# A change to a kernel

A Trainium2 kernel in raw Bass. Each change is traced through the code before it is run; then its result is given, and at the end why.

## The inputs

From the reference program:

~~~python
D_MODEL = 1024
BATCH = 1
SEQ = 1024
DEPTH = 1
DEC_BATCH = 1
DEC_SEQ = 256
PAST_LEN = 128
N_META = 16
HEAD_DIM = 64
N_HEADS = 8
N_KV_HEADS = 2
Q_PER_KV = N_HEADS // N_KV_HEADS
ATTN_W = N_HEADS * HEAD_DIM
KV_W = N_KV_HEADS * HEAD_DIM
REC_W = D_MODEL // 2
REC_BLOCKS = 8
REC_BW = REC_W // REC_BLOCKS
MIX_W = ATTN_W + REC_W
IN_COLS = ATTN_W + 2 * KV_W + 2 * REC_W
CONV_W = 4
CONV_LEFT = 2
RG_C = 8.0
WINDOW = 128
ATTN_BLK = 128
ROT_DIM = HEAD_DIM // 4
ROPE_THETA = 500000.0
N_GROUPS = 4
EXP_PER_GROUP = 8
N_EXPERTS = N_GROUPS * EXP_PER_GROUP
TOP_K = 2
D_EXPERT = D_MODEL // 2
MOE_BLK = 256
EPS = 1e-6
kernel_name = 'hymba_rglru_swa_hier_moe_encoder'
~~~

The reference program's inputs, by name, type and shape:

~~~text
x_prompt: float32 [1, 1024, 1024]
x_sample: float32 [1, 256, 1024]
meta_tokens: float32 [16, 1024]
ln_mix_g: float32 [1, 1024]
w_in: float32 [1, 1024, 1792]
conv_w: float32 [1, 4, 512]
conv_b: float32 [1, 512]
w_rgate_fwd: float32 [1, 8, 64, 64]
b_rgate_fwd: float32 [1, 512]
w_igate_fwd: float32 [1, 8, 64, 64]
b_igate_fwd: float32 [1, 512]
lam_fwd: float32 [1, 512]
w_rgate_bwd: float32 [1, 8, 64, 64]
b_rgate_bwd: float32 [1, 512]
w_igate_bwd: float32 [1, 8, 64, 64]
b_igate_bwd: float32 [1, 512]
lam_bwd: float32 [1, 512]
attn_sink: float32 [1, 8]
g_attn_out: float32 [1, 512]
g_rec_out: float32 [1, 512]
w_out: float32 [1, 1024, 1024]
ln_ffn_g: float32 [1, 1024]
w_router_grp: float32 [1, 1024, 4]
b_router_grp: float32 [1, 4]
w_router_exp: float32 [1, 1024, 32]
b_router_exp: float32 [1, 32]
w_exp_gate: float32 [1, 32, 1024, 512]
w_exp_up: float32 [1, 32, 1024, 512]
w_exp_down: float32 [1, 32, 512, 1024]
ln_final_g: float32 [1024]
~~~

## The kernel

This version passes the check below. Parts that the changes do not touch are left out, as marked.

~~~python
import math
from contextlib import ExitStack
import numpy as np
import concourse.bass as bass
from concourse import mybir
F32 = mybir.dt.float32
F32R = mybir.dt.float32r
I32 = mybir.dt.int32
U32 = mybir.dt.uint32
ALU = mybir.AluOpType
ACT = mybir.ActivationFunctionType
AX = mybir.AxisListType
P = 128
D = 1024
META = 16
SEQS = (1024, 256)
REAL = sum(SEQS)
NB = REAL // P
COLS = META + REAL
KD = D // P
HEADS = 8
HD = 64
ATTN = HEADS * HD
REC = 512
FT = REC // P
# ... lines 26 to 28 left out
BANK = 512
EXP = 32
# ... lines 31 to 35 left out
RING = 2
# ... lines 37 to 49 left out
ROWS = REAL + P
ROUT = 40
# ... lines 52 to 57 left out
        self.nc, self.at, self.next, self.end = nc, at, start, start + size
    def take(self, name, shape, dt=F32):
        tensor = self.nc.alloc_sbuf_tensor_at(name, shape, dt, offset=self.next)
        self.at[name] = self.next
# ... lines 62 to 64 left out
def encoder(nc, a, out):
    top = ExitStack()
    with top:
        def sem(name):
            return top.enter_context(nc.semaphore(name))
        def dram(name, shape, dt):
            return nc.dram_tensor(name, shape, dt, kind="Internal").ap()
# ... lines 72 to 78 stand in the diff
            return top.enter_context(nc.sbuf_tensor(name, shape, dt))
        counts = keep("counts", [P, EXP])
        iota_e = keep("iota_e", [P, EXP])
        ident = keep("ident", [P, P])
        eps_t = keep("eps_t", [P, 1])
        with ExitStack() as mixer:
            at = {}
            def mk(name, shape, dt=F32):
                at[name] = -(-nc.sbuf_base // 32) * 32
                return mixer.enter_context(nc.sbuf_tensor(name, shape, dt))
            mk.at = at
            feat = mk("feat", [P, 2 * FT, COLS])
            k_pre = mk("k_pre", [P, COLS])
# ... lines 92 to 104 stand in the diff
            table, table_in = planned["table"], planned["table_in"]
            recycled = sem("recycled")
            last = mix(nc, mixer, sem, block, at, ps, a, projected, cleared_later, recycled, q_pre, rec, k_dram, v_tok, v_small, ident, eps_t, iota_e,
# ... lines 108 to 115 stand in the diff
    xr = sb("xr", [P, FT, XRW])
    h_hi = sb("h_hi", [P, KD, COLS], F32R)
    h_lo = sb("h_lo", [P, KD, COLS], F32R)
    w_raw = [sb(f"w_raw{s}", [P, KD, P]) for s in range(RING)]
    w_hi = [sb(f"w_hi{s}", [P, KD, P], F32R) for s in range(RING)]
    w_lo = [sb(f"w_lo{s}", [P, KD, P], F32R) for s in range(RING)]
    r_g = sb("r_g", [P, RW])
    i_g = sb("i_g", [P, RW])
    t_g = sb("t_g", [P, RW])
    a_g = sb("a_g", [P, RW])
    h_g = sb("h_g", [P, RW])
    xn = [r_g[:, 0:D], i_g[:, 0:D]]
    x_in = [t_g[:, 0:D], h_g[:, 0:D]]
    zeros = a_g[:, 0:D]
# ... lines 130 to 140 left out
    ssq = [sb(f"ssq{s}", [P, 1]) for s in range(RING)]
# ... lines 142 to 153 left out
    fill_dma = sem("fill_dma")
    eps_set = sem("eps_set")
    squared = sem("squared")
# ... lines 157 to 159 left out
    x_turned = sem("x_turned")
# ... lines 161 to 181 left out
    summed = sem("summed")
    gelu_done = sem("gelu_done")
    rec_done = sem("rec_done")
    k_tables_in = lasting_sem("k_tables_in")
    k_alt_cleared = sem("k_alt_cleared")
    k_swapped = lasting_sem("k_swapped")
# ... lines 188 to 192 left out
    k_stored = lasting_sem("k_stored")
# ... lines 194 to 198 left out
    def rows(t):
# ... lines 200 to 209 left out
    def _(sp):
        sp.dma_start(ident[:, :], a["ident"]).then_inc(consts_in, 16)
        sp.dma_start(g_bc, a["ln_mix_g"][0].partition_broadcast(P)).then_inc(consts_in, 16)
        def load_x(t, s):
            sp.wait_ge(xn_done, free(t))
            src = a["meta"] if isinstance(t, int) and t == 0 else a["x"][bass.ds(t * P - P, P), :]
            sp.dma_start(x_in[s][0:rows(t), :], src).then_inc(x_arrived[s], 16)
# ... lines 217 to 222 left out
        sp.dma_start(list_dram.rearrange("(p c) o -> p (c o)", p=P), spare).then_inc(fill_dma, 16)
        sp.dma_start(h2_dram[REAL:ROWS, :], zeros).then_inc(fill_dma, 16)
# ... lines 225 to 227 left out
        load_x(NB, 0)
        def load_w(f, s):
            sp.wait_ge(w_lo_done, free(f))
            sp.dma_start(w_raw[s][:, :, :], a["w_in"][bass.ds(f, 1), :, :, :].rearrange("o p k c -> p (o k) c")
                         ).then_inc(w_arrived[s], 16)
# ... lines 233 to 240 stand in the diff
                         ).then_inc(gates_in, 16)
        with sp.Fori(0, FT - 1) as k:
            load_gates(k)
            load_w(2 * k + XT + 2, 0)
            load_w(2 * k + XT + 3, 1)
        load_gates(FT - 1)
    @block.gpsimd
    def _(pool):
        pool.memset(zeros, 0.0).then_inc(fills, 1)
        pool.iota(iota_e[:, :], pattern=[[1, EXP]], base=0, channel_multiplier=0,
# ... lines 251 to 255 left out
        pool.wait_ge(x_turned, done(NB))
# ... lines 257 to 259 left out
        for at in (META, META + P + REAL):
# ... lines 261 to 264 left out
        for own, other in ROTATED:
            pool.dma_start(k_alt[own:own + TURN, :], k_pre[other:other + TURN, :]).then_inc(k_swapped, 16)
        pool.wait_ge(v_turned, 1)
        for at in (0, (NB + 1) * P):
            pool.memset(v_tok[:, at:at + P], 0.0).then_inc(v_padded, 1)
# ... lines 270 to 277 left out
    def _(act):
# ... lines 279 to 284 left out
        def norm(t, s, round_):
            n = rows(t)
            act.wait_ge(x_arrived[s], 16 * (round_ + 1))
            act.wait_ge(x_turned, free(t))
            act.activation(xn[s][0:n, :], x_in[s][0:n, :], ACT.Square, accum_out=ssq[s][0:n, :]).then_inc(squared, 1)
            act.wait_ge(squared, t + 1)
            act.activation(rms[s][0:n, :], ssq[s][0:n, :], ACT.Sqrt, bias=eps_t[0:n, :], scale=1.0 / D).then_inc(rms_done, 1)
        def hi(t, s):
            n = rows(t)
            act.wait_ge(x_turned, done(t))
            act.activation(h_hi[:, :, bass.ds(col(t), n)],
                           tr[s].rearrange("p b (k c) -> p (b k) c", c=P)[:, :, 0:n], ACT.Copy).then_inc(h_hi_done, 1)
        def split_w(f, s, round_):
# ... lines 298 to 302 left out
            act.activation(w_hi[s][:, :, :], w_raw[s][:, :, :], ACT.Copy).then_inc(w_hi_done, 1)
        def evacuate(f, s, c, put):
            act.wait_ge(proj_done, NCH * f + c + 1 + 2 * NCH)
            put(ps[:, (NCH * s + c) % 2, :], c).then_inc(proj_out, 1)
# ... lines 307 to 338 left out
        for c in range(NCH):
            for f, dst in enumerate((k_pre, v_pre)):
                n = 2 * c + f
                act.wait_ge(proj_done, n + 1 + 2 * NCH)
                act.activation(dst[:, c * CH:(c + 1) * CH], ps[:, FIRST_BANKS[c][f], 0:CH], ACT.Copy).then_inc(proj_out, 1)
                if n >= 2 * NCH - 2:
                    split_w(f + 2, f, 1)
        for ft in range(FT):
# ... lines 347 to 351 left out
            if ft == 0:
                act.wait_ge(k_summed, 1)
                act.wait_ge(k_sin_done, 1)
                act.activation(k_hi[:, :], k_cos, ACT.Copy).then_inc(k_hi_done, 1)
                act.wait_ge(v_turned, 1)
                act.activation(v_tok[:, P:(NB + 1) * P], ps[:, 2:5, :].rearrange("p b c -> p (b c)")[:, 0:REAL], ACT.Copy
# ... lines 358 to 364 stand in the diff
            act.activation(one(feat, k, 0, COLS), one(feat, k, 0, COLS), ACT.Gelu_apprx_tanh).then_inc(gelu_done, 1)
        def put_feat(k, d):
            return put_flat(lambda c: one(feat, 2 * k + d, c * CH, (c + 1) * CH))
        def recur(k, d, last=False):
            n, f = 2 * k + d, 2 * k + XT + d
            put = put_feat(k, d)
            if not last:
# ... lines 372 to 381 left out
            if d == 0:
                act.wait_ge(summed, k + 1)
# ... lines 384 to 386 left out
            act.activation(r_g[:, :], a_g[:, :], ACT.Square).then_inc(ta_done, 1)
# ... lines 388 to 400 left out
    def last_outputs(act):
        f = FTILES - 1
        act.wait_ge(proj_done, NCH * f + 3 + 2 * NCH)
        act.activation(feat[:, 2 * FT - 1, 2 * CH:3 * CH], ps[:, (NCH + 2) % 2, 0:CH], ACT.Copy).then_inc(proj_out, 1)
        act.wait_ge(proj_out, NCH * (XT + FT) + 2)
        act.activation(feat[:, FT - 1, :], feat[:, FT - 1, :], ACT.Gelu_apprx_tanh).then_inc(gelu_done, 1)
# ... lines 407 to 411 left out
    def scan(dve, k, d):
# ... lines 413 to 415 left out
        if d == 0:
            dve.wait_ge(rec_done, 2 * k + 2)
            dve.tensor_tensor_scan(h_g[:, :], a_g[:, :], i_g[:, :], 0.0, ALU.mult, ALU.add).then_inc(scanned, 1)
        else:
            dve.tensor_tensor_scan(t_g[:, ::-1], a_g[:, ::-1], i_g[:, ::-1], 0.0, ALU.mult,
                                   ALU.add).then_inc(scanned, 1)
    def recurrent(dve, k):
        dve.wait_ge(scanned, 2 * k + 3)
        dve.tensor_tensor(h_g[:, :], h_g[:, :], t_g[:, :], ALU.add).then_inc(summed, 1)
        dve.wait_ge(summed, k + 2)
        dve.wait_ge(gelu_done, k + 1)
        for lo_, hi_, at in ((META, T0, META), (OFF1 + META, RW, T0)):
# ... lines 428 to 430 left out
    def _(dve):
        dve.memset(eps_t[:, :], EPS).then_inc(eps_set, 1)
# ... lines 433 to 437 left out
        dve.sem_inc(summed, 1)
        dve.sem_inc(conv_done, 1)
        dve.sem_inc(rec_done, 2)
        def norm(t, s):
            n = rows(t)
            dve.wait_ge(rms_done, t + 1)
            dve.reciprocal(rstd[s][0:n, :], rms[s][0:n, :]).then_inc(rstd_done, 1)
            dve.wait_ge(rstd_done, t + 1)
            dve.scalar_tensor_tensor(out=xn[s][0:n, :], in0=x_in[s][0:n, :], scalar=rstd[s][0:n, :],
                                     in1=g_bc[0:n, :], op0=ALU.mult, op1=ALU.mult).then_inc(xn_done, 1)
        def lo(t, s):
# ... lines 449 to 451 left out
            dve.tensor_tensor(h_lo[:, :, dst], tr[s].rearrange("p b (k c) -> p (b k) c", c=P)[:, :, 0:n],
                              h_hi[:, :, dst].bitcast(F32), ALU.subtract).then_inc(h_lo_done, 1)
        def split_w(f, s):
            dve.wait_ge(w_hi_done, done(f))
            dve.tensor_tensor(w_lo[s][:, :, :], w_raw[s][:, :, :], w_hi[s][:, :, :].bitcast(F32),
                              ALU.subtract).then_inc(w_lo_done, 1)
# ... lines 458 to 494 left out
        def convolve(ft):
# ... lines 496 to 498 left out
            dve.tensor_scalar(conv, src[0], vec(ft, 0), vec(ft, 4), ALU.mult, ALU.add).then_inc(conv_step, 1)
            for j in range(1, 4):
                dve.wait_ge(conv_step, 3 * ft + j)
                dve.scalar_tensor_tensor(out=conv if j < 3 else one(xr, ft, 0, RW), in0=src[j], scalar=vec(ft, j),
                                         in1=conv, op0=ALU.mult, op1=ALU.add).then_inc(conv_step if j < 3 else conv_done, 1)
# ... lines 504 to 507 left out
        dve.tensor_tensor(k_cos, k_pre[:, :], k_cos, ALU.mult).then_inc(k_cos_done, 1)
# ... lines 509 to 512 left out
        dve.tensor_tensor(k_cos, k_cos, k_sin, ALU.add).then_inc(k_summed, 1)
        for ft in range(FT):
            if ft < FT - 1:
                split_w(X0 + ft + 2, ft % 2)
            if ft == 0:
                dve.wait_ge(k_summed, 1)
                dve.wait_ge(k_hi_done, 1)
                dve.tensor_tensor(k_lo[:, :], k_cos, k_hi[:, :].bitcast(F32), ALU.subtract).then_inc(k_lo_done, 1)
            convolve(ft)
        dve.wait_ge(conv_done, FT + 1)
        def decayed(k, d, last=False):
# ... lines 524 to 529 left out
            dve.scalar_tensor_tensor(out=t_g[:, :], in0=r_g[:, :], scalar=1.0, in1=t_g[:, :],
                                     op0=ALU.add, op1=ALU.mult).then_inc(v_done, 1)
# ... lines 532 to 544 left out
    def _(pe):
        pe.sem_inc(x_turned, RING)
# ... lines 547 to 549 left out
        def turn(t, s):
# ... lines 551 to 556 left out
            mm.then_inc(x_turned, 1)
# ... lines 558 to 612 left out
def mix(nc, ctx, sem, block, at, ps, a, projected, cleared_later, recycled, q_pre, rec, k_dram, v_tok, v_small, ident, eps_t, iota_e, counts,
# ... lines 614 to 672 left out
    junk = nc.alloc_sbuf_tensor_at("junk", [P, ATTN], F32, offset=at["a_lo"])
# ... lines 674 to 681 left out
    xh = [weights.take(f"xh{s}", [P, D]) for s in range(RING)]
    g_ffn = weights.take("g_ffn", [P, D])
    u = weights.take("u", [P, D])
    router = weights.take("router", [P, KD, ROUT])
    before = weights.take("before_sb", [P, P])
# ... lines 687 to 707 left out
    ps_x = ps[:, 7, :]
    waited = sem("m_waited")
# ... lines 710 to 781 left out
    CHUNK = 4 * FE
    q_at, scans_at = at["feat"] + FT * COLS * 4, at["r_g"]
    places = dict(w_gate=(q_at, q_at + CHUNK * 4), w_up=(scans_at, scans_at + CHUNK * 4),
                  w_down=(scans_at + 2 * CHUNK * 4, at["k_win00"]))
# ... lines 786 to 960 left out
    def _(pe):
# ... lines 962 to 992 left out
        def times_v(t):
# ... lines 994 to 1000 left out
            for h in range(HEADS):
                pe.wait_ge(pt_out, HEADS * t + h + 3)
                for j in range(3):
                    last = h == HEADS - 1 and j == 2
# ... lines 1005 to 1052 left out
        def step(t, b1, b2, s):
# ... lines 1054 to 1061 left out
            last = t is None and b1 is None
# ... lines 1063 to 1096 left out
    def _(act):
        def exponentials(t, heads):
# ... lines 1099 to 1101 left out
            for h in heads:
                act.activation(probs[:, h, :], probs[:, h, :], ACT.Exp, bias=nmax[:, h:h + 1],
                               accum_out=rowsum[:, h:h + 1]).then_inc(exp_done, 1)
# ... lines 1105 to 1174 left out
        def step(t, b1, b2, s):
            last = t is None and b1 is None
# ... lines 1177 to 1211 left out
    def _(dve):
# ... lines 1213 to 1219 left out
        def rope_q(t, s):
# ... lines 1221 to 1226 left out
            dve.tensor_tensor(q_sin[:, :].rearrange("p (h c) -> p h c", c=P), q_alt[:, :].rearrange("p (h c) -> p h c", c=P),
                              sin[s][:, :].unsqueeze(1).to_broadcast([P, 4, P]), ALU.mult).then_inc(q_sin_done, 1)
            dve.wait_ge(q_sin_done, t + 1)
            dve.wait_ge(q_cos_done, t + 1)
            dve.tensor_tensor(q_cos[:, :], q_cos[:, :], q_sin[:, :], ALU.add).then_inc(q_summed, 1)
        def rec_split(t):
            dve.wait_ge(r_hi_done, t + 1)
            dve.tensor_tensor(r_lo[:, :, :], rec[:, :, bass.ds(t * P, P)], r_hi[:, :, :].bitcast(F32),
                              ALU.subtract).then_inc(r_lo_done, 1)
        def rec_sum(t):
# ... lines 1237 to 1239 left out
            dve.tensor_reduce(r_sum[:, :], r_sq.rearrange("p k c -> p c k"), AX.X, ALU.add).then_inc(r_sum_done, 1)
# ... lines 1241 to 1244 left out
        def wo_split(ns):
            for n in ns:
                k = WO_ORDER[n]
                dve.wait_ge(wo_hi_done, n + 1)
                dve.scalar_tensor_tensor(out=w_lo[:, k, :], in0=wo_raw[n % 4][:, :], scalar=g_out[:, k:k + 1],
                                         in1=w_hi[:, k, :].bitcast(F32), op0=ALU.mult, op1=ALU.subtract).then_inc(wo_lo_done, 1)
# ... lines 1251 to 1256 left out
        def softmax_max(t, s, heads):
            for h in heads:
# ... lines 1259 to 1266 left out
                dve.tensor_tensor_reduce(probs[:, h, :], ps_sc[h % 2][:, 0:KEYS], mask[s][:, :], HD ** -0.5, sink[:, h:h + 1],
                                         ALU.add, ALU.max, smax[:, h:h + 1]).then_inc(scaled, 1)
# ... lines 1269 to 1271 left out
        def sink_diff(t):
            dve.wait_ge(nmax_done, 2 * t + 2)
            dve.wait_ge(sink_e_done, t) if not isinstance(t, int) or t > 0 else None
            dve.tensor_tensor(sink_d[:, :], sink[:, :], nmax[:, :], ALU.add).then_inc(sink_d_done, 1)
# ... lines 1276 to 1323 left out
        def attn_split(b):
            dve.wait_ge(a_hi_done, b + 1)
            dve.wait_ge(y_done, 4 * b) if not isinstance(b, int) or b > 0 else None
            dve.tensor_tensor(a_lo[:, :, :], ps_t[0][:, :].rearrange("p (k c) -> p k c", c=P), a_hi[:, :, :].bitcast(F32),
                              ALU.subtract).then_inc(a_lo_done, 1)
# ... lines 1329 to 1332 left out
        def residual(b, s, part, i):
# ... lines 1334 to 1341 left out
            dve.scalar_tensor_tensor(out=xh[s][:, half(i)], in0=ps_y[i][:, :], scalar=factor, in1=xh[s][:, half(i)],
                                     op0=ALU.mult, op1=ALU.add).then_inc(y_read, 1)
# ... lines 1344 to 1351 left out
        def place(b, s):
# ... lines 1353 to 1367 left out
            dve.scalar_tensor_tensor(out=addr[s][:, :], in0=block_i[:, :], scalar=float(1 - P * LINE), in1=line2[:, :],
                                     op0=ALU.mult, op1=ALU.add).then_inc(addr_done, 1)
# ... lines 1370 to 1372 left out
        def attn_output(t):
# ... lines 1374 to 1376 left out
            dve.tensor_tensor(den[:, :], rowsum[:, :], sink_e[:, :], ALU.add).then_inc(den_done, 1)
# ... lines 1378 to 1385 left out
            dve.tensor_tensor(attn_o[:, :].rearrange("p (h c) -> p h c", c=HD), ps_o[:, :].rearrange("p (h c) -> p h c", c=HD),
                              rden[:, :].unsqueeze(2).to_broadcast([P, HEADS, HD]), ALU.mult).then_inc(ao_done, 1)
# ... lines 1388 to 1435 left out
        split_q(0)
        projected["finish"](dve)
        dve.wait_ge(sink_in, 16)
        run(dve, step)
# ... lines 1440 to 1446 stand in the diff
             n_col=gates.take("n_col", [P, 1]), blocks_i=gates.take("blocks_i", [P, EXP], I32))
    for name in ("blocks", "block_end", "before_n", "weighed"):
        t[name] = gates.take(name, [P, EXP])
    for name in ("n_experts", "n_blocks", "offset", "real"):
        t[name] = gates.take(name, [P, 1])
    t["row"] = gates.take("row", [P, FIELDS])
    t["row_i"] = gates.take("row_i", [P, FIELDS], I32)
    t["set_up"] = sem("p_set_up")
    t["table_in"] = sem("p_table_in")
    @block.gpsimd
# ... lines 1457 to 1462 left out
def plan(nc, sem, planned, counts, table_dram):
# ... lines 1464 to 1469 left out
    def make_table(dve):
# ... lines 1471 to 1486 left out
        then(dve.tensor_scalar(row[:, 0:1], n_experts[:, :], float(EXP - 1), None, ALU.min))
        then(dve.tensor_scalar(real[:, :], n_experts[:, :], float(EXP), None, ALU.is_lt))
        then(dve.scalar_tensor_tensor(out=row[:, 2:3], in0=offset[:, :], scalar=0.0, in1=real[:, :],
                                      op0=ALU.is_equal, op1=ALU.mult))
        then(dve.tensor_tensor(offset[:, :], offset[:, :], real[:, :], ALU.mult))
        then(dve.scalar_tensor_tensor(out=row[:, 1:2], in0=n_experts[:, :], scalar=float(BLKS), in1=offset[:, :],
                                      op0=ALU.mult, op1=ALU.add))
        then(dve.tensor_scalar(row[:, 3:4], block_end[:, EXP - 1:EXP], -2.0, None, ALU.add))
        then(dve.tensor_copy(row_i[:, :], row[:, :]))
        assert n[0] == PLAN_STEPS
    def store_table(sp):
        sp.wait_ge(step, PLAN_STEPS)
        sp.dma_start(table_dram, row_i[0:MAXBLK, :]).then_inc(table_out, 16)
# ... lines 1500 to 1506 stand in the diff
    def sb(name, shape, dt=F32):
        return ctx.enter_context(nc.sbuf_tensor(name, shape, dt))
    def over(name, shape, offset, dt=F32):
        return nc.alloc_sbuf_tensor_at(name, shape, dt, offset=offset)
    def chunks(name, offset):
        return [over(f"{name}{c}", [P, CHUNK], offset + c * CHUNK * 4, F32R) for c in range(2)]
    yg_at, q_at = at["feat"], at["feat"] + FT * COLS * 4
    raw_g, raw_u, raw_d = (raws[w] for w in ("w_gate", "w_up", "w_down"))
# ... lines 1515 to 1521 stand in the diff
    x_lo = over("ex_lo", [P, KD, P], at["v_tok"], F32R)
    y = over("y_sb", [P, D], at["u"])
    silu = over("silu", [P, FE], at["a_hi"])
    hid = over("hid", [P, FE], at["a_lo"])
# ... lines 1526 to 1546 stand in the diff
    g_hi_done, u_hi_done, d_hi_done = sem("e_g_hi_done"), sem("e_u_hi_done"), sem("e_d_hi_done")
    g_lo_done, u_lo_done, d_lo_done = sem("e_g_lo_done"), sem("e_u_lo_done"), sem("e_d_lo_done")
    g_used, u_used, d_used = sem("e_g_used"), sem("e_u_used"), sem("e_d_used")
    lists_in = sem("e_lists_in")
    first_listed = sem("e_first_listed")
# ... lines 1552 to 1558 left out
    x_turned = sem("e_x_turned")
    x_hi_done = sem("e_x_hi_done")
    x_lo_done = sem("e_x_lo_done")
# ... lines 1562 to 1566 left out
    y_out = sem("e_y_out")
# ... lines 1568 to 1570 left out
    squared = sem("c_squared")
    rms_done = sem("c_rms_done")
    rstd_done = sem("c_rstd_done")
    normed = sem("c_normed")
    stored = sem("c_stored")
    tail_listed = sem("e_tail_listed")
# ... lines 1577 to 1584 stand in the diff
    l_lo_done = sem("e_l_lo_done")
    gates = (raw_g, g_hi, g_lo, g_arrived, g_hi_done, g_lo_done, g_used)
    ups = (raw_u, u_hi, u_lo, u_arrived, u_hi_done, u_lo_done, u_used)
    downs = (raw_d, d_hi, d_lo, d_arrived, d_hi_done, d_lo_done, d_used)
    def field(eng, n, c, top):
        at = FIELDS * n + c
        where = slice(at, at + 1) if isinstance(n, int) else bass.ds(at, 1)
        return eng.value_load(table[0:1, where], min_val=0, max_val=top)
    def is_new(eng, m):
        return field(eng, m, 2, 1)
    def blocks_less_2(eng):
        return eng.value_load(table[0:1, 3:4], min_val=EXP - 2, max_val=MOSTBLK - 2)
    @block.sync
    def _(sp):
        def load(weights, k, e, c, kind):
            raw, arrived = kind[0], kind[3]
            src = weights[bass.ds(e, 1), :, :].rearrange("o (c p k) f -> c p (o k f)", p=P, k=k)[c]
            sp.dma_start(raw[c][:, :], src).then_inc(arrived[c], 16)
        def load_new(m, weights, k, kind):
            e, new = field(sp, m, 0, EXP - 1), is_new(sp, m)
            lo_done, arrived = kind[5], kind[3]
            for c in range(2):
                sp.wait_ge(lo_done, 2 * m - 1 + c)
                sp.sem_inc(waited_sp, 1)
# ... lines 1609 to 1619 left out
        sp.wait_ge(table_in, 16)
        sp.wait_ge(x_in, 16)
        sp.sem_inc(waited_sp, 1)
# ... lines 1623 to 1626 left out
        load_new(1, a["w_down"], KDN, downs)
        sp.dma_start(g_final[:, :], a["ln_final_g"][0].partition_broadcast(P)).then_inc(g_in, 16)
        most = blocks_less_2(sp)
        with sp.Fori(0, most - 1) as i:
            load_new(i + 3, a["w_gate"], KG, gates)
            load_new(i + 3, a["w_up"], KG, ups)
# ... lines 1633 to 1648 stand in the diff
            sp.dma_start(out[b * P:(b + 1) * P, :], z[b]).then_inc(stored, 16)
        sp.wait_ge(stored, 16 * NB)
    @block.gpsimd
    def _(pool):
        def copy_list(m, dst, done):
# ... lines 1654 to 1657 left out
            pool.tensor_copy(dst[:, :], lists[:, bass.ds(col, 1), :].rearrange("p o c -> p (o c)")).then_inc(done, 1)
        def gather(m):
            if isinstance(m, int) and m == 0:
                pool.wait_ge(first_listed, 16)
            else:
                pool.wait_ge(x_in, 16 * m)
                pool.wait_ge(x_turned, m)
                pool.sem_inc(waited, 1)
                copy_list(m, ix_x, x_listed)
                pool.wait_ge(x_listed, m)
            pool.sem_inc(waited, 1)
            pool.indirect_dma_start(x[:, :], None, u_dram, bass.IndirectOffsetOnAxis(ap=ix_x[:, 0:1], axis=0),
                                    bounds_check=REAL - 1, oob_is_err=False).then_inc(x_in, 16)
        def list_y(m):
            if not isinstance(m, int) or m > 0:
                pool.wait_ge(y_added, 16 * m)
                pool.sem_inc(waited, 1)
            copy_list(m, ix_y, y_listed)
        def add_to_h2(m):
            pool.wait_ge(y_out, m + 2)
            pool.sem_inc(waited, 1)
            pool.indirect_dma_start(h2_dram, bass.IndirectOffsetOnAxis(ap=ix_y[:, 0:1], axis=0), y[:, :], None,
                                    compute_op=ALU.add).then_inc(y_added, 16)
        pool.wait_ge(recycled, 1)
# ... lines 1682 to 1689 left out
        pool.wait_ge(table_in, 16)
        for m in range(1, 3):
            gather(m)
        most = blocks_less_2(pool)
        with pool.Fori(0, most - 1) as i:
# ... lines 1695 to 1697 left out
        copy_list(most, ix_a, tail_listed)
        copy_list(most + 1, ix_b, tail_listed)
        add_to_h2(most - 1)
        pool.wait_ge(tail_listed, 2)
        pool.wait_ge(y_added, 16 * most)
# ... lines 1703 to 1723 stand in the diff
    def _(pe):
        pe.wait_ge(recycled, 1)
        pe.sem_inc(y_out, 1)
        pe.sem_inc(h_lo_done, 1)
        def turn_x(m):
            pe.wait_ge(x_in, 16 * m + 16)
            if not isinstance(m, int) or m > 0:
                pe.wait_ge(x_lo_done, m)
            for c in range(2):
                for k in range(KG):
                    mm = pe.transpose(ps_x[:, c, k * P:(k + 1) * P], x[:, c * FE + k:(c + 1) * FE:KG], ident[:, :])
                if c == 0 and isinstance(m, int) and m == 0:
                    mm.then_inc(x0_turned, 1)
            mm.then_inc(x_turned, 1)
        def product(ps, n, kind):
            hi, lo, lo_done, used = kind[1], kind[2], kind[5], kind[6]
            for c in range(2):
                pe.wait_ge(lo_done, 2 * n + c + 1)
                if isinstance(n, int) and n == 0:
                    pe.wait_ge(x0_lo_done, 1) if c == 0 else pe.wait_ge(x_lo_done, 1)
# ... lines 1744 to 1748 left out
        def gate(n):
            if not isinstance(n, int) or n > 0:
                pe.wait_ge(x_lo_done, n + 1)
# ... lines 1752 to 1765 left out
        def down(m, ready, need, his, los):
            pe.wait_ge(h_lo_done, m + 2)
            pe.wait_ge(y_out, m + 1)
            for c in range(2):
                pe.wait_ge(ready, need + c)
                for k in range(KDN):
                    for i in range(2):
                        cols = slice(k * D + i * BANK, k * D + (i + 1) * BANK)
                        for j, (h, w) in enumerate(((h_hi, his), (h_hi, los), (h_lo, his))):
                            mm = pe.matmul(ps_y[:, i, :], h[:, c * KDN + k, :], w[c][:, cols],
                                           start=(c == 0 and k == 0 and j == 0), stop=(c == 1 and k == KDN - 1 and j == 2))
# ... lines 1777 to 1782 left out
        pe.wait_ge(table_in, 16)
        most = blocks_less_2(pe)
        with pe.Fori(0, most) as i:
            gate(i + 1)
            turn_hid(i)
# ... lines 1788 to 1798 stand in the diff
        def split(m, kind):
            raw, hi, arrived, hi_done, used = kind[0], kind[1], kind[3], kind[4], kind[6]
            for c in range(2):
                act.wait_ge(arrived[c], 16 * m + 16)
                if not isinstance(m, int) or m > 0:
                    act.wait_ge(used, 2 * m - 1 + c)
                act.activation(hi[c][:, :], raw[c][:, :], ACT.Copy).then_inc(hi_done, 1)
# ... lines 1806 to 1815 left out
        def x_split(m):
            act.wait_ge(x_turned, m + 1)
            act.activation(x_hi[:, :, :], ps_x[:, :, :].rearrange("p b (k c) -> p (b k) c", c=P), ACT.Copy).then_inc(x_hi_done, 1)
# ... lines 1819 to 1823 left out
        def hid_split(m):
            act.wait_ge(hid_turned, m + 1)
            act.activation(h_hi[:, :, :], ps_h[:, :].rearrange("p (k c) -> p k c", c=P), ACT.Copy).then_inc(h_hi_done, 1)
        def y_from_psum(m, ix):
# ... lines 1828 to 1830 left out
            else:
                act.wait_ge(tail_listed, 2)
                act.wait_ge(y_added, 16 * m)
            act.activation(y[:, :], ps_y[:, :, :].rearrange("p b c -> p (b c)"), ACT.Copy,
                           scale=ix[:, 1:2].bitcast(F32)).then_inc(y_out, 1)
        act.wait_ge(recycled, 1)
# ... lines 1837 to 1841 left out
        act.activation(x_hi[:, 0:KG, :], ps_x[:, 0, :].rearrange("p (k c) -> p k c", c=P), ACT.Copy).then_inc(x0_hi_done, 1)
        act.wait_ge(x_turned, 1)
        act.activation(x_hi[:, KG:KD, :], ps_x[:, 1, :].rearrange("p (k c) -> p k c", c=P), ACT.Copy).then_inc(x_hi_done, 1)
        split(0, downs)
        silu_of(0)
        act.wait_ge(table_in, 16)
# ... lines 1848 to 1850 left out
        most = blocks_less_2(act)
        with act.Fori(0, most) as i:
# ... lines 1853 to 1856 left out
            split_new(i + 2, ups)
            y_from_psum(i, ix_y)
            split_new(i + 1, downs)
        def root(b):
            act.wait_ge(squared, b + 1)
# ... lines 1862 to 1868 stand in the diff
            square_of(b, z[b])
# ... lines 1870 to 1883 stand in the diff
        act.wait_ge(summed, 3)
        square_of(NB + 1, z_b)
    @block.vector
    def _(dve):
        def split(m, kind):
            raw, hi, lo, hi_done, lo_done = kind[0], kind[1], kind[2], kind[4], kind[5]
            for c in range(2):
                dve.wait_ge(hi_done, 2 * m + c + 1)
                dve.tensor_tensor(lo[c][:, :], raw[c][:, :], hi[c][:, :].bitcast(F32), ALU.subtract).then_inc(lo_done, 1)
# ... lines 1893 to 1902 left out
        def x_split(m):
            dve.wait_ge(x_hi_done, m + 1)
            dve.tensor_tensor(x_lo[:, :, :], ps_x[:, :, :].rearrange("p b (k c) -> p (b k) c", c=P),
                              x_hi[:, :, :].bitcast(F32), ALU.subtract).then_inc(x_lo_done, 1)
        def hidden(n):
            dve.wait_ge(u_used, 2 * n + 2)
            dve.wait_ge(silu_done, n + 1)
            if not isinstance(n, int) or n > 0:
                dve.wait_ge(hid_turned, n)
            dve.tensor_tensor(hid[:, :], ps_u[:, :], silu[:, :], ALU.mult).then_inc(hid_done, 1)
        def hid_split(m):
            dve.wait_ge(h_hi_done, m + 1)
            dve.tensor_tensor(h_lo[:, :, :], ps_h[:, :].rearrange("p (k c) -> p k c", c=P), h_hi[:, :, :].bitcast(F32),
                              ALU.subtract).then_inc(h_lo_done, 1)
        dve.wait_ge(recycled, 1)
# ... lines 1918 to 1920 left out
        dve.tensor_tensor(x_lo[:, 0:KG, :], ps_x[:, 0, :].rearrange("p (k c) -> p k c", c=P), x_hi[:, 0:KG, :].bitcast(F32),
                          ALU.subtract).then_inc(x0_lo_done, 1)
        dve.wait_ge(x_hi_done, 1)
        dve.tensor_tensor(x_lo[:, KG:KD, :], ps_x[:, 1, :].rearrange("p (k c) -> p k c", c=P), x_hi[:, KG:KD, :].bitcast(F32),
                          ALU.subtract).then_inc(x_lo_done, 1)
        split(0, ups)
        split(0, downs)
        dve.wait_ge(table_in, 16)
        split_new(1, gates)
        hidden(0)
        x_split(1)
        split_new(1, ups)
        most = blocks_less_2(dve)
        with dve.Fori(0, most) as i:
            hid_split(i)
            split_new(i + 2, gates)
            hidden(i + 1)
            x_split(i + 2)
            split_new(i + 2, ups)
# ... lines 1940 to 1976 stand in the diff
    def feature_tiles(w):
        w = w.reshape(KD, P, -1)
        q = [np.r_[h * HD:(h + 1) * HD, (h + 4) * HD:(h + 5) * HD] for h in range(4)]
        k, v, *rec = (np.arange(c, c + P) for c in range(ATTN, w.shape[2], P))
# ... lines 1981 to 1984 left out
    gates = np.zeros((FT, P, 4, P), f)
# ... lines 1986 to 1991 left out
    router = np.zeros((D, ROUT), f)
# ... lines 1993 to 2008 left out
    last = (SEQS[0] // P - 1, NB - 1)
# ... lines 2010 to 2013 left out
    before = (np.arange(P)[:, None] < np.arange(P)[None, :]).astype(f)
# ... lines 2015 to 2049 left out
~~~

## The check

Each version is built for the chip and then run in the instruction-level simulator with its race detector on. The run must end, and the outputs must be finite and agree with the reference within bounds. A version can fail by a data race, a semaphore race, a deadlock, NaN or inf, wrong values, a read of memory that it has not written, or a refusal by the build. The simulator fills memory that was never written with NaN and refuses most reads of bytes that still belong to an earlier tile.

## Change 1, to the kernel above

~~~diff
--- before.py
+++ after.py
@@ -72,7 +72,6 @@
         h2_dram = dram("h2_dram", [ROWS, D], F32)
         u_dram = dram("u_dram", [REAL, D], F32)
         k_dram = dram("k_dram", [P, 2, 2, META + P + REAL + P], F32R)
-        late_dram = dram("late_dram", [ROWS, D], F32)
         list_dram = dram("list_dram", [P * LINE, 2], I32)
         table_dram = dram("table_dram", [MAXBLK, FIELDS], I32)
         def keep(name, shape, dt=F32):
@@ -92,13 +91,13 @@
             v_tok = mk("v_tok", [P, (NB + 2) * P])
             v_small = mk("v_small", [META, P])
             ps = mixer.enter_context(nc.psum_tensor("ps", [P, 8, BANK], F32))
-            block = mixer.enter_context(nc.Block())
+            block = mixer.enter_context(nc.Block(no_gpsimd_drain=True))
             early, cleared_later = ExitStack(), []
             def early_sem(name):
                 cleared_later.append(early.enter_context(nc.semaphore(name)))
                 return cleared_later[-1]
             projected = project(nc, early_sem, sem, block, mk, ps, a, feat, k_pre, v_tok, v_small, ident, eps_t, iota_e, list_dram, h2_dram,
-                                late_dram, k_dram)
+                                k_dram)
             yg, q_pre = feat[:, 0:FT, :], feat[:, FT:2 * FT, :]
             rec = yg[:, :, META:COLS]
             planned = plan_tensors(nc, at, sem, block, projected)
@@ -108,8 +107,8 @@
                        counts, h2_dram, u_dram, list_dram)
             early.close()
             make_table, store_table = plan(nc, sem, planned, counts, table_dram)
-            experts(nc, mixer, sem, block, at, ps, a, last, ident, eps_t, table, table_in, make_table, store_table, recycled, list_dram, u_dram, h2_dram, late_dram, out)
-def project(nc, sem, lasting_sem, block, mk, ps, a, feat, k_pre, v_tok, v_small, ident, eps_t, iota_e, list_dram, h2_dram, late_dram, k_dram):
+            experts(nc, mixer, sem, block, at, ps, a, last, ident, eps_t, table, table_in, make_table, store_table, recycled, list_dram, u_dram, h2_dram, out)
+def project(nc, sem, lasting_sem, block, mk, ps, a, feat, k_pre, v_tok, v_small, ident, eps_t, iota_e, list_dram, h2_dram, k_dram):
     sb = mk
     X0 = 2
     XT = X0 + FT
@@ -233,8 +232,6 @@
         with sp.Fori(0, XT // 2) as i:
             load_w(2 * i + 2, 0)
             load_w(2 * i + 3, 1)
-        for b in range(ROWS // P):
-            sp.dma_start(late_dram[b * P:(b + 1) * P, :], zeros).then_inc(fill_dma, 16)
         def load_gates(k):
             sp.wait_ge(gates_done, 4 * k + 1)
             sp.dma_start(gates[:, :, :], a["gates"][bass.ds(k, 1), :, :, :].rearrange("o p g c -> p (o g) c")
@@ -358,7 +355,7 @@
                                ).then_inc(v_out, 1)
                 act.activation(v_small[:, :], ps[0:META, 5, 0:P], ACT.Copy).then_inc(v_out, 1)
         act.wait_ge(lam_step, LAM_STEPS)
-        act.wait_ge(fill_dma, 32 + 16 * ROWS // P)
+        act.wait_ge(fill_dma, 32)
         act.wait_ge(k_stored, K_STORES)
         def gelu(k):
             act.wait_ge(proj_out, NCH * (XT + k + 1) + 2)
@@ -1440,7 +1437,6 @@
     return raws, raw_in, dict(y_done=y_done, y_read=y_read, u_out=u_out, u_done=u_done, h2_out=h2_out, listed=listed, r_lo_done=r_lo_done,
                               logits_done=logits_done, u_t_out=u_t_out)
 PLAN_STEPS = 17
-EARLY = 4
 def plan_tensors(nc, at, sem, block, projected):
     gates = Area(nc, at, at["gates"], 4 * P * 4)
     t = dict(table=gates.take("table", [1, MAXBLK * FIELDS], I32), ones=gates.take("p_ones", [P, EXP]),
@@ -1500,7 +1496,7 @@
         sp.wait_ge(table_out, 16)
         sp.dma_start(table[:, :], table_dram.rearrange("(o n) c -> o (n c)", o=1)).then_inc(table_in, 16)
     return make_table, store_table
-def experts(nc, ctx, sem, block, at, ps, a, last, ident, eps_t, table, table_in, make_table, store_table, recycled, list_dram, u_dram, h2_dram, late_dram, out):
+def experts(nc, ctx, sem, block, at, ps, a, last, ident, eps_t, table, table_in, make_table, store_table, recycled, list_dram, u_dram, h2_dram, out):
     KG, KDN = 4, 2
     CHUNK = KG * FE
     raws, raw_in, mixed = last
@@ -1515,7 +1511,6 @@
     g_hi, g_lo = chunks("g_hi", at["wo_hi"]), chunks("g_lo", at["wo_hi"] + 2 * CHUNK * 4)
     u_hi, u_lo = chunks("u_hi", at["wo_lo"]), chunks("u_lo", at["wo_lo"] + 2 * CHUNK * 4)
     d_hi, d_lo = chunks("d_hi", at["probs"]), chunks("d_lo", yg_at)
-    z_late = over("z_late", [P, D], at["router"])[:, :]
     x = over("ex", [P, D], yg_at + 2 * CHUNK * 4)
     lists = over("lists", [P, LINE, 2], q_at + 2 * CHUNK * 4, I32)
     x_hi = over("ex_hi", [P, KD, P], at["g_ffn"], F32R)
@@ -1526,21 +1521,27 @@
     h_hi = over("hid_hi", [P, FT, P], at["rec_hi"], F32R)
     h_lo = over("hid_lo", [P, FT, P], at["rec_lo"], F32R)
     g_final = over("g_final", [P, D], at["k_pre"])
-    z = [t[:, i * D:(i + 1) * D] for t in (*raw_g, *raw_u) for i in range(2)]
-    z += [over(f"cz{s}", [P, D], at[f"xh{s}"])[:, :] for s in range(2)]
+    z = [over(f"cz{s}", [P, D], at[f"xh{s}"])[:, :] for s in range(2)]
+    z += [t[:, i * D:(i + 1) * D] for t in (*raw_u, *raw_d) for i in range(2)]
     z_a = over("z_a", [P, D], at["k_win00"] + CHUNK * 4)[:, :]
     z_b = over("z_b", [P, D], at["k_win00"] + CHUNK * 4 + D * 4)[:, :]
     ix_x = sb("ix_x", [P, 2], I32)
     ix_y = sb("ix_y", [P, 2], I32)
     ix_a = sb("ix_a", [P, 2], I32)
     ix_b = sb("ix_b", [P, 2], I32)
+    ix_own = sb("ix_own", [P, 1], I32)
+    row_a = sb("row_a", [P, 1])
+    doubled = sb("doubled", [P, 1])
+    rows_b = over("rows_b", [P, P], at["before_sb"])
+    same = over("same", [P, P], at["ones_m"])
     ssq = sb("c_ssq", [P, NB + 2])
     rms = sb("c_rms", [P, NB + 2])
     rstd = sb("c_rstd", [P, NB + 2])
     ps_g, ps_u = ps[:, 0, :], ps[:, 1, :]
     ps_x, ps_y = ps[:, 2:4, :], ps[:, 4:6, :]
     ps_h = ps[:, 6, :]
-    square = ps_x.rearrange("p b c -> p (b c)")
+    ps_rows = ps[:, 7, 0:P]
+    ps_same = ps[:, 2:4, :]
     waited = sem("e_waited")
     waited_sp = sem("e_waited_sp")
     g_arrived, u_arrived, d_arrived = (raw_in[w] for w in ("w_gate", "w_up", "w_down"))
@@ -1577,8 +1578,11 @@
     a_in = sem("c_a_in")
     b_in = sem("c_b_in")
     summed = sem("c_summed")
-    late_out = sem("c_late_out")
-    late_in = sem("c_late_in")
+    rows_done = sem("c_rows_done")
+    rows_turned = sem("c_rows_turned")
+    same_done = sem("c_same_done")
+    same_added = sem("c_same_added")
+    last_in = [sem(f"c_last_in{c}") for c in range(2)]
     a_stored = sem("c_a_stored")
     b_stored = sem("c_b_stored")
     l_hi_done = sem("e_l_hi_done")
@@ -1633,16 +1637,17 @@
             load_new(i + 2, a["w_down"], KDN, downs)
         last = field(sp, most + 1, 0, EXP - 1)
         for c in range(2):
-            sp.wait_ge(d_lo_done, 2 * most + 1 + c)
+            sp.wait_ge(g_lo_done, 2 * most + 3 + c)
             sp.sem_inc(waited_sp, 1)
-            load(a["w_down"], KDN, last, c, downs)
-        sp.wait_ge(g_lo_done, 2 * most + 4)
-        sp.sem_inc(waited_sp, 1)
+            load(a["w_down"], KDN, last, c, (raw_g, None, None, last_in))
         sp.wait_ge(u_lo_done, 2 * most + 4)
         sp.sem_inc(waited_sp, 1)
         sp.wait_ge(y_added, 16 * most)
         sp.sem_inc(waited_sp, 1)
         for b in range(NB):
+            if b == 6:
+                sp.wait_ge(d_lo_done, 2 * most + 2)
+                sp.sem_inc(waited_sp, 1)
             sp.dma_start(z[b], h2_dram[b * P:(b + 1) * P, :]).then_inc(z_in[b], 16)
         for b in range(NB):
             sp.wait_ge(normed, b + 1)
@@ -1703,21 +1708,17 @@
         pool.sem_inc(waited, 1)
         for ix, rows, done in ((ix_a, z_a, a_in), (ix_b, z_b, b_in)):
             pool.indirect_dma_start(rows, None, h2_dram, bass.IndirectOffsetOnAxis(ap=ix[:, 0:1], axis=0)).then_inc(done, 16)
-        pool.wait_ge(y_out, most + 2)
-        pool.sem_inc(waited, 1)
-        pool.indirect_dma_start(late_dram, bass.IndirectOffsetOnAxis(ap=ix_a[:, 0:1], axis=0), y[:, :], None).then_inc(late_out, 16)
-        pool.wait_ge(late_out, 16)
-        pool.indirect_dma_start(z_late, None, late_dram, bass.IndirectOffsetOnAxis(ap=ix_b[:, 0:1], axis=0)).then_inc(late_in, 16)
+        pool.wait_ge(same_done, 3)
         pool.wait_ge(stored, 16 * NB)
         pool.wait_ge(normed, NB + 1)
         pool.sem_inc(waited, 1)
-        pool.indirect_dma_start(out, bass.IndirectOffsetOnAxis(ap=ix_a[:, 0:1], axis=0), z_a, None,
+        pool.indirect_dma_start(out, bass.IndirectOffsetOnAxis(ap=ix_own[:, 0:1], axis=0), z_a, None,
                                 bounds_check=REAL - 1, oob_is_err=False).then_inc(a_stored, 16)
-        pool.wait_ge(a_stored, 16)
         pool.wait_ge(normed, NB + 2)
         pool.sem_inc(waited, 1)
         pool.indirect_dma_start(out, bass.IndirectOffsetOnAxis(ap=ix_b[:, 0:1], axis=0), z_b, None,
                                 bounds_check=REAL - 1, oob_is_err=False).then_inc(b_stored, 16)
+        pool.wait_ge(a_stored, 16)
         pool.wait_ge(b_stored, 16)
         pool.sem_inc(waited, 1)
     @block.tensor
@@ -1788,11 +1789,20 @@
             up(i + 1)
             turn_x(i + 2)
             down(i, d_lo_done, 2 * i + 1, d_hi, d_lo)
+        def same_rows(i):
+            pe.matmul(ps_same[:, i, :], same[:, :], y[:, i * BANK:(i + 1) * BANK], start=True, stop=True).then_inc(same_added, 1)
         gate(most + 1)
         turn_hid(most)
+        pe.wait_ge(rows_done, 2)
+        pe.transpose(ps_rows, rows_b[:, :], ident[:, :]).then_inc(rows_turned, 1)
         down(most, d_lo_done, 2 * most + 1, d_hi, d_lo)
         up(most + 1)
+        pe.wait_ge(same_done, 1)
+        pe.wait_ge(y_out, most + 2)
+        pe.wait_ge(x_lo_done, most + 2)
+        same_rows(0)
         turn_hid(most + 1)
+        same_rows(1)
         down(most + 1, l_lo_done, 1, g_hi, g_lo)
     @block.scalar
     def _(act):
@@ -1862,7 +1872,7 @@
             act.activation(rms[:, b:b + 1], ssq[:, b:b + 1], ACT.Sqrt, bias=eps_t[:, :], scale=1.0 / D).then_inc(rms_done, 1)
         def square_of(b, rows):
             act.wait_ge(squared, b) if b else None
-            act.activation(square[:, :], rows, ACT.Square, accum_out=ssq[:, b:b + 1]).then_inc(squared, 1)
+            act.activation(x[:, :], rows, ACT.Square, accum_out=ssq[:, b:b + 1]).then_inc(squared, 1)
             root(b)
         def square_z(b):
             act.wait_ge(z_in[b], 16)
@@ -1870,14 +1880,17 @@
         silu_of(most + 1)
         hid_split(most)
         for c in range(2):
-            act.wait_ge(d_arrived[c], 16 * most + 32)
+            act.wait_ge(last_in[c], 16)
             act.wait_ge(g_used, 2 * most + 4)
-            act.activation(g_hi[c][:, :], raw_d[c][:, :], ACT.Copy).then_inc(l_hi_done, 1)
+            act.activation(g_hi[c][:, :], raw_g[c][:, :], ACT.Copy).then_inc(l_hi_done, 1)
+        act.wait_ge(x_turned, most + 2)
+        for b in range(2):
+            square_z(b)
         y_from_psum(most, ix_a)
-        for b in range(EARLY):
+        for b in range(2, 5):
             square_z(b)
         hid_split(most + 1)
-        for b in range(EARLY, NB):
+        for b in range(5, NB):
             square_z(b)
         act.wait_ge(summed, 1)
         square_of(NB, z_a)
@@ -1940,37 +1953,47 @@
             split_new(i + 1, downs)
         def last_down(c):
             dve.wait_ge(l_hi_done, c + 1)
-            dve.tensor_tensor(g_lo[c][:, :], raw_d[c][:, :], g_hi[c][:, :].bitcast(F32), ALU.subtract).then_inc(l_lo_done, 1)
+            dve.tensor_tensor(g_lo[c][:, :], raw_g[c][:, :], g_hi[c][:, :].bitcast(F32), ALU.subtract).then_inc(l_lo_done, 1)
         def norm(b, rows):
             dve.wait_ge(rms_done, b + 1)
             dve.reciprocal(rstd[:, b:b + 1], rms[:, b:b + 1]).then_inc(rstd_done, 1)
             dve.wait_ge(rstd_done, b + 1)
             dve.scalar_tensor_tensor(out=rows, in0=rows, scalar=rstd[:, b:b + 1], in1=g_final[:, :],
                                      op0=ALU.mult, op1=ALU.mult).then_inc(normed, 1)
+        dve.wait_ge(tail_listed, 2)
+        dve.tensor_copy(rows_b[:, :], ix_b[:, 0:1].to_broadcast([P, P])).then_inc(rows_done, 1)
+        dve.tensor_copy(row_a[:, :], ix_a[:, 0:1]).then_inc(rows_done, 1)
         hid_split(most)
         last_down(0)
+        dve.wait_ge(rows_done, 2)
+        dve.wait_ge(rows_turned, 1)
+        dve.tensor_scalar(same[:, :], ps_rows, row_a[:, 0:1], None, ALU.is_equal).then_inc(same_done, 1)
+        dve.wait_ge(same_done, 1)
+        dve.tensor_reduce(doubled[:, :], same[:, :], AX.X, ALU.max).then_inc(same_done, 1)
+        dve.wait_ge(same_done, 2)
+        dve.scalar_tensor_tensor(out=ix_own[:, :], in0=doubled[:, :], scalar=float(4 * ROWS), in1=row_a[:, :],
+                                 op0=ALU.mult, op1=ALU.add).then_inc(same_done, 1)
         last_down(1)
         dve.wait_ge(g_in, 16)
-        for b in range(EARLY // 2):
-            norm(b, z[b])
-        hidden(most + 1)
-        for b in range(EARLY // 2, EARLY):
+        for b in range(2):
             norm(b, z[b])
         dve.wait_ge(a_in, 16)
         dve.wait_ge(y_out, most + 2)
         dve.tensor_tensor(z_a, z_a, y[:, :], ALU.add).then_inc(summed, 1)
+        norm(2, z[2])
+        hidden(most + 1)
+        norm(3, z[3])
         hid_split(most + 1)
-        for b in range(EARLY, NB - 1):
+        for b in range(4, NB):
             norm(b, z[b])
-        dve.wait_ge(late_in, 16)
+        norm(NB, z_a)
+        dve.wait_ge(same_added, 2)
         dve.wait_ge(b_in, 16)
-        dve.tensor_tensor(z_b, z_b, z_late, ALU.add).then_inc(summed, 1)
+        dve.tensor_tensor(z_b, z_b, ps_same.rearrange("p b c -> p (b c)"), ALU.add).then_inc(summed, 1)
         dve.wait_ge(summed, 2)
         dve.wait_ge(d_used, 2 * most + 4)
         dve.scalar_tensor_tensor(out=z_b, in0=ps_y[:, :, :].rearrange("p b c -> p (b c)"), scalar=ix_b[:, 1:2].bitcast(F32),
                                  in1=z_b, op0=ALU.mult, op1=ALU.add).then_inc(summed, 1)
-        norm(NB - 1, z[NB - 1])
-        norm(NB, z_a)
         norm(NB + 1, z_b)
 def layouts(i):
     f = np.float32
~~~

### Trace

1. Hunks in order:
 - `late_dram` goes, with its 11 zero fills. The `fill_dma` wait falls from `32 + 16 * ROWS // P` to 32.
 - `nc.Block(no_gpsimd_drain=True)`.
 - `EARLY` and `z_late` go.
 - `z` becomes cz0, cz1, then the halves of `raw_u` and `raw_d`.
 - New SBUF: `ix_own`, `row_a`, `doubled`, `rows_b` (at `before_sb`), `same` (at `ones_m`).
 - New PSUM views: `ps_rows` (bank 7), `ps_same` (banks 2-3). The `square` scratch moves from `ps_x` to `x`.
 - Semaphores: two go; `rows_done`, `rows_turned`, `same_done`, `same_added` and `last_in[2]` come.
 - SP loads the last `w_down` into `raw_g`.
 - Pool drops the late scatter and gather, stores `z_a` by `ix_own`, and moves the `a_stored` wait to the end.
 - PE gets one transpose and two `same_rows` products. ACT and DVE tails are reordered.

2. Fill count. ROWS = 1280+128 = 1408, so 11 fills are removed, 176 counts. The printed fills of `list_dram` and `h2_dram` give 32, and the old constant was 32+176. The wait at 32 still holds both reads of `zeros` (`a_g`) before the recurrence. Closed.

3. Does `z` still have NB = 10 entries? CHUNK = 4*512 = 2048, two halves of 1024 per chunk; 2 + 4 (`raw_u`) + 4 (`raw_d`) = 10. z[0..1] are cz, z[2..5] `raw_u`, z[6..9] `raw_d`, so `if b == 6` is the right place for the `raw_d` guard.

4. Last weights into `raw_g`. Gate splits run for m = 0..most+1, so `g_lo_done` ends at 2*most+4 and chunk c of the last finishes at 2*most+3+c, which is SP's wait. `lo` reads `raw` after `hi_done`, so ACT's read is over as well. `load` uses only kind[0] and kind[3], so the Nones are never touched. With k=2, the row is 2*1024 = 2048 = CHUNK. Bodies of `split_new` are left out; the count formula agrees with the old wait for 2*most+4. ACT then waits `last_in[c]` 16 and `g_used` 2*most+4 before rewriting `g_hi`; `g_lo` is rewritten after `l_hi_done`, later still. This ordering holds.

5. Reuse of `raw_d` and `raw_u`. Down splits run for 0..most (`split_new(i + 1, downs)`, i to most-1), so `d_lo_done` reaches 2*most+2, the number waited for before z[6]. The extra down no longer uses `raw_d`. `u_lo_done` reaches 2*most+4 through `split_new(i + 2, ups)`. Both counts are met.

6. Is `x` free as scratch? Its last reader is `turn_x(most + 1)`, giving `x_turned` most+2; ACT waits `act.wait_ge(x_turned, most + 2)` before `square_z(0)`. Gathers stop at most+1 and precede that transpose. Successive squares wait `squared, b`. Size 4096 B at `yg_at`+16384 ends at 20480, within 4*1296*4 = 20736. Safe.

7. Do banks 2-3 collide? `same_rows(0)` waits `x_lo_done, most + 2`, so DVE's read by `x_split(most + 1)`, which itself follows ACT's `x_hi_done`, is over. ACT no longer writes `ps_x`. Each product is 512 fp32, one bank, with `start=True`. DVE reads both banks only after `same_added` 2. Bank 7 is written by the transpose after `rows_done` 2 and read after `rows_turned`; the earlier user `ps_x` of the mixer is before this tail. PSUM is ordered.

8. Arithmetic of the match. `rows_b[p, :]` = row_b[p]; transposed, `ps_rows[p, q]` = row_b[q]. `same[p, q]` is 1 where row_b[q] equals row_a[p]. The product gives out[q] = sum over p of same[p,q]*y[p], that is, block a's contribution to the same token in b. The value replaces what `z_late` carried, zero elsewhere included. Real rows are unique within a block, because a block has one expert. Operands are fp32 in SBUF, output PSUM. Row numbers under 1408 are exact in fp32.

9. Could a padding row's y spoil the sum through 0*NaN? Padding rows of `x` keep old data when the gather skips them; `x` lies over `feat`, which was written. Any initial fill is in left-out lines, so nothing printed puts NaN there. Padding may match padding, which affects only rows at or above REAL, never stored.

10. Stores. `doubled` is the row maximum of `same`; `ix_own` = 5632*doubled + row_a. A doubled row is out of bounds and skipped by `bounds_check=REAL - 1`; b stores it with the full sum: h2 + a's y + b's y. An undoubled row is stored by a alone. Both scatters follow `stored` 16*NB. They are now unordered with each other: do they overlap? Real rows left in a's list do not occur in b's, so the bytes are disjoint. Only a detector that takes the whole `out` as the footprint of an indirect write would object; nothing printed shows which. This is the leading doubt.

11. Operand legality. DVE's `tensor_scalar` has one PSUM tensor and an SBUF pointer scalar. `z_b + ps_same` has one PSUM input, as has the final `ps_y` step. The I32 output of `ix_own` is an ordinary DVE conversion. Pool touches no PSUM.

12. Same-engine hazards on DVE. `row_a` is read after `rows_done` 2, `same` after `same_done` 1, `doubled` after `same_done` 2; Pool waits `same_done` 3. `rows_b` and `same` overlie mixer constants, whose PE results the mixer consumed long before; the definition of `ones_m` is left out.

13. Deadlock search. DVE first waits `tail_listed` 2 before `hid_split(most)`. Pool reaches those copies after its loop, whose last add is at most for block most-2: `y_out` from ACT's trip most-2. `gather(most + 1)` needs `turn_x(most)` in PE's trip most-2. Neither needs `hid_split(most)`. Three lines of that loop are unseen, but `add_to_h2(most - 1)` is printed after the copies. Then PE: `turn_hid(most)`, transpose, `down(most)`, `up(most + 1)`, with no unmet wait.

14. PE next waits `same_done` 1, then `y_out` most+2. ACT gives it after `square_z(0)`, `square_z(1)` and `down(most)`. Those squares need `y_added` 16*most, from `y_out` most+1 (PE's seed plus blocks 0..most-1). DVE: norm 0, 1, `z_a` add, `norm(2)`, `hidden(most + 1)`; ACT supplies squares 2..4 before `hid_split(most + 1)`, which needs `turn_hid(most + 1)` after `hidden`. No cycle.

15. Normalisation order is 0..9, NB, NB+1 on both engines, so `rms_done, b + 1` and SP's `normed, b + 1` match. ACT's `summed` 1 comes from `z_a`, before `norm(NB)`. `summed` 3 ends the chain. `z_a` is squared only after its add, and the columns `ssq[NB]`, `ssq[NB+1]` exist.

16. Block end. Pool itself waits `a_stored` and `b_stored`, SP waits `stored`, so dropping the drain leaves no printed DMA open. Acceptance of the keyword is a builder matter. SBUF growth is three [P, 1] tensors, and semaphores grow by four; neither total can be formed.

17. Weighing. Every count traced agrees and no hazard was followed to a failure. The riskiest access is the unordered pair of scatters into `out`, closed by `in0=doubled[:, :], scalar=float(4 * ROWS)`, which sends shared rows out of bounds. A footprint-wide race report would be the likeliest failure; a pass is expected.

Verdict before the run: it passes the check (chance of passing: 80 in 100).

### Result

The version passed the check. It also gave the right result on a Trainium2 chip.

## Why change 1 passed

A near version failed with a data race:

~~~text
RaceCondition: Single-core race (core 0)
WRITE(c_junk_5597) without proper synchronization with prior op READ(rows_b_5612) which is PE instruction #5390, but this WRITE is only synchronized with PE instructions through #5389.
Prior Instruction I-6675 :  PE Matmult wait:S[c_rows_done]>=2 out=[dt.float32@ps_set+3584:[[4096, 128], [1, 128]]] in=[dt.float32@ident_set:[[128, 128], [1, 128]], dt.float32@rows_b_5612_set:[[128, 128], [1, 128]]] start_tensor_calc=True stop_tensor_calc=True is_transpose=True tile_size=(128, 128) tile_position=(0, 0)  update:S[c_rows_turned]++1
[cut]
~~~

From that version to this one:

~~~diff
--- before.py
+++ after.py
@@ -1512,5 +1512,4 @@
     u_hi, u_lo = chunks("u_hi", at["wo_lo"]), chunks("u_lo", at["wo_lo"] + 2 * CHUNK * 4)
     d_hi, d_lo = chunks("d_hi", at["probs"]), chunks("d_lo", yg_at)
-    junk = over("c_junk", [P, D], at["router"])
     x = over("ex", [P, D], yg_at + 2 * CHUNK * 4)
     lists = over("lists", [P, LINE, 2], q_at + 2 * CHUNK * 4, I32)
@@ -1874,5 +1873,5 @@
         def square_of(b, rows):
             act.wait_ge(squared, b) if b else None
-            act.activation(junk[:, :], rows, ACT.Square, accum_out=ssq[:, b:b + 1]).then_inc(squared, 1)
+            act.activation(x[:, :], rows, ACT.Square, accum_out=ssq[:, b:b + 1]).then_inc(squared, 1)
             root(b)
         def square_z(b):
@@ -1885,4 +1884,5 @@
             act.wait_ge(g_used, 2 * most + 4)
             act.activation(g_hi[c][:, :], raw_g[c][:, :], ACT.Copy).then_inc(l_hi_done, 1)
+        act.wait_ge(x_turned, most + 2)
         for b in range(2):
             square_z(b)
~~~

The easiest place to break was the scratch that ACT's squares overwrite. This version writes `x[:, :]`: 4096 bytes at `yg_at` + 16384, ending at 20480, inside FT\*COLS\*4 = 20736. The last readers of `x` are PE's transposes in `turn_x(most + 1)`, whose end raises `x_turned` to most+2, and `act.wait_ge(x_turned, most + 2)` precedes `square_z(0)`. No gather follows block most+1.

The near version wrote `junk` at `at["router"]`, also 4096 bytes. `router` holds 8\*40\*4 = 1280 bytes and `before_sb` is taken next, so with consecutive slots (the advance in `take` is left out) `junk` covers `rows_b`, which lies at `before_sb`. The message names the pair: ACT's write of `c_junk` against PE's transpose reading `rows_b`, #5390, with synchronization only through #5389. That transpose follows `turn_hid(most)`; ACT's earlier waits, `g_used` and likely the one in `hid_split(most)`, stop before it, and no ACT wait before the first squares covers `rows_turned`.

The rule comes from the message: a write must be synchronized with the prior read of the same bytes. Moving the scratch removes the overlap. Keeping `x` without the added wait was not run; `g_used` at 2\*most+4 likely already covers those reads, since matmuls complete in program order.

The trace in hindsight. Step 6 decided it: place, size and last reader of `x` are all correct.

Step 2 is false in "both reads of `zeros`": of the two printed fills only the `h2_dram` one reads `zeros`; the `list_dram` one reads `spare`, whose definition is left out. The count of 32 stands.

The pass settles, for the simulator, step 10's doubt about the two scatters into `out` and step 16's about the dropped drain. It also gives no sign of the NaN that step 9 asked about.

Steps 8 (rows unique within a block, padding at or above REAL), 9, 12 and 13 rested partly on left-out lines; step 7 took the mixer's use of bank 7 to be over.

To carry over. When a change places a new buffer over an old name's address, or moves a scratch, add up the bytes to see which other views the full size covers, then find a wait on the last reader of each before the first write.
